# A change to a kernel

A Trainium2 kernel in raw Bass. Each change is traced through the code before it is run; then its result is given, and at the end why.

## The inputs

From the reference program:

~~~python
D_MODEL = 1024
BATCH = 1
SEQ = 512
DEPTH = 2
N_A = DEPTH // 2
N_B = DEPTH - N_A
PLE_DIM = 256
N_HEADS = 16
HEAD_DIM = 64
ROPE_DIM = 32
QK_DIM = HEAD_DIM + ROPE_DIM
Q_LORA = 384
KV_LORA = 256
MIX_WIDTH = N_HEADS * HEAD_DIM
MLA_IN = Q_LORA + KV_LORA + ROPE_DIM + MIX_WIDTH
SB_IN = 2 * MIX_WIDTH
ROPE_THETA = 10000.0
Q_BLOCK = 128
EPS = 1e-6
N_A_LAYERS = DEPTH // 2
N_B_LAYERS = DEPTH - N_A_LAYERS
CHUNK = 128
A_EXPAND = 2
A_WIDTH = A_EXPAND * D_MODEL
A_GROUPS = 16
A_GROUP_DIM = A_WIDTH // A_GROUPS
N_Q_HEADS = D_MODEL // HEAD_DIM
N_KV_HEADS = max(1, N_Q_HEADS // 8)
Q_PER_KV = N_Q_HEADS // N_KV_HEADS
B_WIDTH = N_Q_HEADS * HEAD_DIM
KV_WIDTH = N_KV_HEADS * HEAD_DIM
WINDOW = 128
EPS_2 = 1e-5
_drawn_inputs = setup_inputs
def setup_inputs(seed=0):
    out = dict(first_inputs(seed))
    for name, value in second_inputs(seed + 1).items():
        if name != "x":
            out[name + "_2"] = value
    return out
def setup_inputs(seed=0):
    import zlib
    import numpy as np
    out = dict(_drawn_inputs(seed))
    spreads = {}
    factors = {'mla_ln_g': 8.0,
     'mla_q_norm_g': 8.0,
     'mla_kv_norm_g': 8.0,
     'mla_q_head_g': 8.0,
     'mla_k_head_g': 8.0,
     'kv_ln_g': 8.0,
     'sb_ln_g': 8.0,
     'a_norm_g_2': 8.0,
     'a_ln_g_2': 31.36,
     'a_ln_b_2': 28.855,
     'a_bs_2': 8.0,
     'kv_norm_g_2': 23.258,
     'b_kv_2': 19.404,
     'b_norm_g_2': 21.512,
     'b_bq_2': 8.0,
     'b_sinks_2': 182.264,
     'final_norm_g_2': 20.359}
    for name, (base, spread) in spreads.items():
        noise = np.random.default_rng([zlib.crc32(name.encode()), seed]).standard_normal(out[name].shape)
        drawn = base * np.exp(spread * noise) if base else spread * noise
        out[name] = __import__('jax').numpy.asarray(drawn.astype(out[name].dtype))
    for name, factor in factors.items():
        out[name] = (out[name] * factor).astype(out[name].dtype)
    return out
~~~

## The kernel

This version passes the check below. Parts that the changes do not touch are left out, as marked.

~~~python
import numpy as np
from contextlib import ExitStack
import concourse.bass as bass
from concourse import mybir
F32 = mybir.dt.float32
F32R = mybir.dt.float32r
I32 = mybir.dt.int32
ALU = mybir.AluOpType
ACT = mybir.ActivationFunctionType
AX = mybir.AxisListType
P = 128
T = 512
MB = T // P
D = 1024
KD = D // P
HEADS = 16
PAIRS = HEADS // 2
HD = 64
ROPE = 32
# ... lines 20 to 23 left out
GROUPS = 16
# ... lines 25 to 27 left out
KEY_BANK = [(0, 0), (1, 0), (2, 0), (2, 256)]
KEY_COL = [0, 512, 896, 1152]
QRY_BANK = [(2, 0), (2, 128), (1, 0), (0, 0)]
QRY_COL = [0, 128, 384, 768]
TRI = 1280
def constants():
    i = np.arange(P)
    half = ROPE // 2
# ... lines 36 to 53 left out
    at, cols = 0, {}
    for name, a in parts.items():
        cols[name] = (at, at + a.shape[1])
        at += a.shape[1]
# ... lines 58 to 60 left out
        self.name, self.w, self.kt, self.groups, self.token_major = name, w, kt, groups, token_major
        self.acts, self.items = acts, items
        self.n = len(groups)
        self.lpg = (kt + 1) // 2
# ... lines 65 to 74 stand in the diff
        assert self.n - self.n0 == self.per, (self.n - self.n0, self.per)
        self.n, self.off = self.n0 + self.per * count, 0
def program(nc, ins, out, cols):
    ctx = ExitStack()
    with ctx:
        build(nc, ctx, ins, out, cols)
def build(nc, ctx, ins, out, cols):
    sems = {}
    def S(name):
        if name not in sems:
            sems[name] = ctx.enter_context(nc.semaphore(name))
        return sems[name]
    base = 16512
    at = [base]
# ... lines 89 to 95 left out
    a0h, a0l = keep("a0h", [P, KD, T], F32R), keep("a0l", [P, KD, T], F32R)
# ... lines 97 to 101 left out
    tmp = [keep(f"tmp{s}", [P, T]) for s in range(2)]
# ... lines 103 to 109 left out
    ident, keep_t, inv_mla = (cst[:, slice(*cols[n])] for n in ("ident", "keep_t", "inv_mla"))
    ident_r = keep("ident_r", [P, P], F32R)
    neg_tri_r = keep("neg_tri_r", [P, P], F32R)
    neg_one_r = keep("neg_one_r", [P, P], F32R)
    causal_r = keep("causal_r", [P, P], F32R)
    strict_r = keep("strict_r", [P, P], F32R)
    window_r = keep("window_r", [P, 2 * P], F32R)
    ones = keep("ones", [P, P])
# ... lines 118 to 125 left out
    def put(name, shape, kb, dt=F32, of=None):
        off = (R2 if of is None else of) + int(kb * 1024)
        assert of is not None or off + int(np.prod(shape[1:])) * 4 <= nc.sbuf_usable_end, name
        return nc.alloc_sbuf_tensor_at(name, shape, dt, offset=off)
    ps = [nc.alloc_psum_tensor(f"ps{b}", [P, T], F32) for b in range(8)]
# ... lines 131 to 141 left out
    pr = put("pr", [P, TRI], 0)
# ... lines 143 to 160 left out
    sp_h, sp_l = put("sp_h", [P, TRI], 20, F32R), put("sp_l", [P, TRI], 25, F32R)
    a_T = put("a_T", [P, TRI], 80)
    v_g = put("v_g", [P, GROUPS, MB, P], 0)
# ... lines 164 to 170 stand in the diff
    bq_tok = put("bq_tok", [P, MB, D], 32)
    bkv_tok = put("bkv_tok", [P, MB, KVW], 48)
    k_dup = put("k_dup", [P, MB, 2, 2 * HD], 52)
    k2T = put("k2T", [P, 2, T], 56)
    v_dup = put("v_dup", [P, 2, MB, P], 60)
# ... lines 176 to 182 stand in the diff
    out_tok = put("out_tok", [P, MB, D], 32)
    sm = [0]
    def little(*shape):
# ... lines 186 to 195 left out
    q_ss, k_ss = little(HEADS, MB), little(HEADS, MB)
    mx, nb, ssum, rsum, esink = little(MB), little(MB), little(MB), little(MB), little(MB)
    nb_w, ssum_w, es_w = ([little(MB) for _ in range(2)] for _ in range(3))
# ... lines 199 to 280 left out
    def _(sp_):
        sp_.dma_start(cst[:, :], ins["consts"][:, 0:ncst]).then_inc(S("cst_in"), 16)
        for m in range(MB):
            sp_.dma_start(x_tok[:, m, :], ins["x"][0, m * P:(m + 1) * P, :]).then_inc(S(f"x_in{m}"), 16)
# ... lines 285 to 306 left out
    def _(pe):
# ... lines 308 to 311 left out
        def group(L, g, i=None, bias=None):
            G = L.group0 + g
            banks = ps[4 * (G % 2):4 * (G % 2) + 4]
            if G >= 2:
                pe.wait_ge(S(group_read[G - 2][0]), group_read[G - 2][1] + (0 if i is None else 8 * i))
            w = L.groups[g][1]
            for k in range(L.kt):
                r = L.load0 + g * L.lpg + k // 2
                if k % 2 == 0:
                    pe.wait_ge(S("lo_ready"), (r + 1) + (0 if i is None else 2 * L.lpg * i))
# ... lines 322 to 335 left out
        def linear(name, bias=None):
# ... lines 337 to 344 left out
        def norm(r, G):
# ... lines 346 to 353 left out
            pe.matmul(bank[:, :], ones[:, :], sq[0][:, :], start=True, stop=True).then_inc(S("rstd_done"), 1)
# ... lines 355 to 358 left out
        pe.transpose(ps[7][:, 64:64 + MB], pos_f[:, :], ident[0:MB, 0:MB]).then_inc(S("gains_T"), 1)
# ... lines 360 to 373 left out
        G = lin["q_up"].group0
# ... lines 375 to 383 left out
        def to_T(s, ring, sem):
            for m in range(MB):
                t = pe.transpose(ps[7][0:QK, m * P:(m + 1) * P], ring[s][:, m, :], ident)
            t.then_inc(S(sem), 1)
        def mla_q(h, s):
            pe.wait_ge(S("qk_ring"), 2 * h + 2)
            if not (isinstance(h, int) and h == 0):
                pe.wait_ge(S("kT_ok"), h)
            to_T(s, q_ring, "qT_done")
        def mla_k(h, s):
            pe.wait_ge(S("qT_ok"), h + 1)
            to_T(s, k_ring, "kT_done")
# ... lines 396 to 417 stand in the diff
        def mla_values(h, pair, first):
            pe.wait_ge(S("pT_a"), h + 1)
            pe.wait_ge(S("pT_b"), h + 1)
            pe.wait_ge(S("v_ok"), pair + 1)
            if not first:
                pe.wait_ge(S("o_read"), h)
            for j in range(MB):
                t = pe.matmul(ps[6][:, j * P:T], v_pair[:, j, :], prT[:, KEY_COL[j]:KEY_COL[j] + T - j * P],
                              start=j == 0, stop=j == MB - 1, skip_group_check=True)
            t.then_inc(S("o_done"), 1)
        def mla_pair(i, first=False, last=False):
# ... lines 429 to 442 left out
        G = lin["kv_up"].group0
# ... lines 444 to 448 left out
        mla_pair(0, first=True)
# ... lines 450 to 492 left out
        def sb_values(h, s, pair):
            pe.wait_ge(S("a_done"), h + 1)
            pe.wait_ge(S("v2_ok"), pair + 1)
# ... lines 496 to 499 left out
        def sb_pair(i, first=False, last=False):
# ... lines 501 to 516 left out
        G = lin["sb_gate"].group0
# ... lines 518 to 521 left out
        sb_pair(0, first=True)
# ... lines 523 to 525 left out
        pe.wait_ge(S("o2_read"), HEADS - 2)
# ... lines 527 to 534 left out
        for g in range(GROUPS):
            t = pe.transpose(ps[4 * ((lin["g_v"].group0 + 1) % 2) + g // 4][:, (g % 4) * P:(g % 4 + 1) * P], ws_tok[:, g, :], ident)
            if g % 4 == 3:
                t.then_inc(S("ws_T"), 1)
        pe.wait_ge(S("ws_ok"), 4)
        linear("g_v")
# ... lines 541 to 547 stand in the diff
                pe.wait_ge(S("vr_ok"), g + 1)
# ... lines 549 to 557 stand in the diff
        pe.wait_ge(S("rows2_in"), 32)
        linear("b_kv", bias=bkv_row)
        linear("b_q", bias=bq_row)
        linear("b_gate")
# ... lines 562 to 568 stand in the diff
            t.then_inc(S("bqT_done" if e else "k2_T"), 1)
        pe.wait_ge(S("k2_ok"), 2)
        def win_scores(h, s, e):
            rows = slice(HD * s, HD * s + HD)
            for n in range(MB):
                bank, c = ps[2 * s + n // 2], (n % 2) * 256
                q = bqT[rows, n * P:(n + 1) * P]
                if n == 0:
                    pe.matmul(bank[:, P:2 * P], q, k2T[rows, e, 0:P], start=True, stop=False, skip_group_check=True)
                    pe.matmul(bank[:, P:2 * P], ident_r[:, :], window_r[:, P:2 * P], start=False, stop=True, skip_group_check=True)
                else:
                    pe.matmul(bank[:, c:c + 256], q, k2T[rows, e, (n - 1) * P:(n + 1) * P], start=n == 2, stop=False, skip_group_check=True)
# ... lines 581 to 619 stand in the diff
        for k in range(KD):
            pe.wait_ge(S("fin_ready"), k + 1)
            for m in range(MB):
                t = pe.transpose(ps[2 * m + k // 4][:, (k % 4) * P:(k % 4 + 1) * P], tmp[k % 2][:, m * P:(m + 1) * P], ident)
            t.then_inc(S("fin_T"), 1)
    @block.scalar
    def _(act):
        link = Chain(act, S("act_chain"))
        def split(r, i=None):
# ... lines 629 to 635 left out
            act.activation(w_hi[r % 2][:, 0:nk, 0:w], stage[r % 4][:, 0:nk, 0:w], ACT.Copy).then_inc(S("hi_ready"), 1)
        def hi(s):
            act.wait_ge(S("src_ready"), source(s))
            src, h, _ = parts(s)
            act.activation(h, src, ACT.Copy).then_inc(S("act_hi"), 1)
        def used(name):
            act.wait_ge(S("ring_used"), end_load(name))
        def group_done(L, g, i=None):
            act.wait_ge(S("ring_used"), L.load0 + (g + 1) * L.lpg + (0 if i is None else i * 2 * L.lpg))
# ... lines 645 to 671 left out
        def chunk(t, k):
            return t[:, k, :] if isinstance(k, int) else t[:, bass.ds(k, 1), :]
        def silu_gate(L, g, n, bank):
            act.activation(sg[:, 4 * g + n, :], bank[:, :], ACT.Silu).then_inc(S(L.read), 1)
        def copy_to(t, scale=1.0):
            def read(L, g, n, bank):
                act.activation(chunk(t, 4 * g + n), bank[:, :], ACT.Copy, scale=scale).then_inc(S(L.read), 1)
            return read
        def copy_rows(t):
            def read(L, g, n, bank):
                act.activation(t[:, n, g * T:(g + 1) * T], bank[:, :], ACT.Copy).then_inc(S(L.read), 1)
# ... lines 683 to 685 left out
        for t, name in ((neg_tri_r, "neg_tri"), (causal_r, "causal"), (strict_r, "strict_t"), (window_r, "window")):
            a, b = cols[name]
            act.activation(t[:, :], masks[:, a - m0:b - m0], ACT.Copy).then_inc(S("masks_ok"), 1)
        act.wait_ge(S("cst_in"), 16)
        act.activation(ident_r[:, :], ident, ACT.Copy).then_inc(S("masks_ok"), 1)
# ... lines 691 to 700 left out
        def latent_squares():
            act.wait_ge(S("mla_cq_read"), 8)
            for m in range(MB):
                for (a, b), to in (((0, Q_LORA), lat_ss[:, m:m + 1]), ((Q_LORA, Q_LORA + KV_LORA), lat_ss[:, MB + m:MB + m + 1]),
                                   ((Q_LORA + KV_LORA, 672), kr_ss[:, m, :])):
                    last = act.activation(lat_sq[:, m, a:b], proj[:, m, a:b], ACT.Square, accum_out=to)
            last.then_inc(S("lat_sq"), 1)
# ... lines 708 to 710 left out
        def q_read(L, g, n, bank):
            act.activation(q_tok[:, n, g * T:(g + 1) * T], bank[:, :], ACT.Copy).then_inc(S(L.read), 1)
        act.wait_ge(S("kr_ok"), 1)
        linear("q_up", q_read)
        def squares_tok(src, n, step):
            if step:
                act.wait_ge(S("tok_red"), step)
            act.activation(sq_tok[:, 0:n].rearrange("p (h d) -> p h d", h=HEADS), src, ACT.Square).then_inc(S("tok_sq"), 1)
        def q_squares(m):
            def do():
                if m == 0:
                    act.wait_ge(S("q_up_read"), 12)
                squares_tok(q_tok[:, m, :].rearrange("p (h d) -> p h d", h=HEADS), HEADS * QK, m)
            return do
        def kv_read(L, g, n, bank):
            act.activation(kv_tok[:, n, 4 * g:4 * g + 4, :], bank[:, :].rearrange("p (h d) -> p h d", h=4), ACT.Copy)\
               .then_inc(S(L.read), 1)
        linear("kv_up", kv_read, [q_squares(m) for m in range(MB)])
        act.wait_ge(S("kv_up_read"), 16)
        for m in range(MB):
            squares_tok(kv_tok[:, m, :, 0:HD], HEADS * HD, MB + m)
# ... lines 732 to 757 stand in the diff
            head_T(b, 1, "qT_done", qT, "q", "qT_ok")
            probs(a, 0, first)
            head_T(b, 1, "kT_done", kT, "k", "kT_ok")
            if not first:
                act.wait_ge(S("o_done"), a)
            hs = slice(2 * i, 2 * i + 2) if isinstance(i, int) else bass.ds(2 * i, 2)
            act.activation(v_pair[:, :, :].rearrange("p m (a d) -> p m a d", a=2), kv_tok[:, :, hs, HD:2 * HD], ACT.Copy)\
               .then_inc(S("v_ok"), 1)
            probs_T(a, first)
            if not first:
                o_hi(i - 1, a0h, "o_read", "o_mla")
            if not last:
# ... lines 770 to 776 left out
        mla_pair(0, first=True)
# ... lines 778 to 816 left out
        def kq_hi(i, first=False):
            if not first:
                act.wait_ge(S("z_done"), 2 * i)
            act.activation(kq_h[0][:, :], chunk(kT_sh, i), ACT.Copy).then_inc(S("kq_hi"), 1)
            act.activation(kq_h[1][:, :], chunk(qT_sb, i), ACT.Copy).then_inc(S("kq_hi"), 1)
        def soft(h, s, first=False):
# ... lines 823 to 829 left out
            act.activation(sp[s][:, :], sp[s][:, :], ACT.Ln, bias=1.0).then_inc(S("soft_done"), 1)
        def weights(h, s, first=False):
# ... lines 832 to 837 left out
        def sb_pair(i, first=False, last=False):
            a, b = 2 * i, 2 * i + 1
            soft(b, 1, first)
            if not last:
# ... lines 842 to 844 left out
            vs = v_sh[:, :, i * P:(i + 1) * P] if isinstance(i, int) else v_sh[:, :, bass.ds(i * P, P)]
            act.activation(v_pair2[:, :, :], vs, ACT.Copy).then_inc(S("v2_ok"), 1)
            weights(a, 0, first)
            if not first:
                o_hi(i - 1, a0h, "o2_read", "o_sb")
            if not last:
# ... lines 851 to 856 stand in the diff
        with act.Fori(1, PAIRS - 1) as i:
            link.begin(i, 1, 4)
            sb_pair(i)
        link.end(PAIRS - 2)
        sb_pair(PAIRS - 1, last=True)
        o_hi(PAIRS - 1, a0h, "o2_read", "o_sb")
# ... lines 863 to 866 left out
        def v_read(L, g, n, bank):
            gs = slice(4 * g, 4 * g + 4) if isinstance(g, int) else bass.ds(4 * g, 4)
            act.activation(v_g[:, gs, n, :], bank[:, :].rearrange("p (g d) -> p g d", g=4), ACT.Copy).then_inc(S(L.read), 1)
        def g_silu(L, g, n, bank):
            act.wait_ge(S("sgm_free"), 4 * g + n + 1)
            act.activation(sgm[n % 2][:, :], bank[:, :], ACT.Silu).then_inc(S(L.read), 1)
        linear("g_v", v_read)
# ... lines 874 to 886 stand in the diff
                    act.activation(buf[:, bass.ds(2 * i + s, 1), :], tmp[s][:, :], ACT.Copy).then_inc(S("act_hi"), 1)
        def x_square(r):
            def read(L, g, n, bank):
# ... lines 890 to 895 left out
        linear("b_kv", None, [hi_two("h_bq", t) for t in range(4)])
        linear("b_q", copy_rows(bq_tok))
        linear("b_gate", silu_gate)
# ... lines 899 to 931 stand in the diff
            for m in range(MB):
                act.activation(out_tok[:, m, h * T:(h + 1) * T], ps[2 * m + h][:, :], ACT.Copy).then_inc(S("out_ready"), 1)
    @block.vector
    def _(dve):
        link = Chain(dve, S("dve_chain"))
        def split(r, i=None):
# ... lines 938 to 940 left out
            dve.wait_ge(S("hi_ready"), r + 1 + (0 if i is None else 8 * i))
# ... lines 942 to 950 left out
        def group_done(L, g, i=None):
            dve.wait_ge(S("ring_used"), L.load0 + (g + 1) * L.lpg + (0 if i is None else i * 2 * L.lpg))
# ... lines 953 to 974 left out
        def chunk(t, k):
            return t[:, k, :] if isinstance(k, int) else t[:, bass.ds(k, 1), :]
        def add_square(r, k):
# ... lines 978 to 982 left out
            dve.tensor_tensor(acc[:, :], sq[0][:, :] if k == 1 else acc[:, :], sq[k % 2][:, :], ALU.add).then_inc(S("acc_done"), 1)
        def norm(r, eps, G):
            dve.wait_ge(S("norm_done"), r + 1)
            dve.tensor_scalar(nrm, ps[4 * (G % 2)][:, 0:MB], 1.0 / D, eps, ALU.mult, ALU.add).then_inc(S("nrm_in"), 1)
# ... lines 987 to 992 left out
        def normed(name, k):
            s = first_item[name] + k
            tmp_free(name, k)
            dve.scalar_tensor_tensor(tmp[s % 2][:, :], xT[:, k, :], gain(name, k), rstd[:, :], ALU.mult, ALU.mult)\
               .then_inc(S("src_ready"), 1)
# ... lines 998 to 1005 left out
        dve.memset(ones[:, :], 1.0).then_inc(S("ones_ok"), 1)
# ... lines 1007 to 1021 left out
        def angles():
# ... lines 1023 to 1037 left out
            dve.tensor_scalar(turns, turns, float(np.pi / 2), None, ALU.add).then_inc(S("angles"), 2)
# ... lines 1039 to 1067 left out
        def latent(k):
# ... lines 1069 to 1071 left out
            dve.tensor_scalar(tmp[s % 2][:, :], ps[k][:, :], gain("latent", k), None, ALU.mult).then_inc(S("src_ready"), 1)
        stream("latent", 5, latent)
        linear("q_up")
        def sums_tok(to, n, step):
            dve.wait_ge(S("tok_sq"), step + 1)
            dve.tensor_reduce(to, sq_tok[:, 0:n].rearrange("p (h d) -> p h d", h=HEADS), AX.X, ALU.add).then_inc(S("tok_red"), 1)
        def q_sums(m):
            sums_tok(q_ss[:, :, m], HEADS * QK, m)
            if m == MB - 1:
                dve.wait_ge(S("tok_red"), MB)
                dve.tensor_scalar(q_ss, q_ss, 1e-6 * QK, None, ALU.add).then_inc(S("q_ss_in"), 1)
        linear("kv_up", None, [(lambda m: lambda: q_sums(m))(m) for m in range(MB)])
        for m in range(MB):
            sums_tok(k_ss[:, :, m], HEADS * HD, MB + m)
        dve.wait_ge(S("tok_red"), 2 * MB)
        for m in range(MB):
            t = dve.tensor_scalar(k_ss[:, :, m], k_ss[:, :, m], kr_ss[:, m, :], None, ALU.add)
        link(t)
# ... lines 1090 to 1109 stand in the diff
                dve.wait_ge(S("o_done"), h)
            dve.tensor_copy(prT[:, T:T + 384], ps[4][:, 0:384])
            dve.tensor_copy(prT[:, T + 384:TRI], ps[5][:, 0:384]).then_inc(S("pT_b"), 1)
        def o_gate(h, s, pair, bank, done, read, name):
            dve.wait_ge(S(done), h + 1)
            dve.wait_ge(S("act_lo"), pair + first_item[name])
            rows = slice(HD * s, HD * s + HD)
            g = sg[rows, pair, :] if isinstance(pair, int) else sg[rows, bass.ds(pair, 1), :]
            dve.tensor_tensor(tmp[0][rows, :], bank[rows, :], g, ALU.mult).then_inc(S(read), 1)
        def o_lo(pair, h, l, name):
            dve.wait_ge(S("act_hi"), pair + (first_item[name] + 1))
            dve.tensor_tensor(chunk(l, pair), tmp[0][:, :], chunk(h, pair), ALU.subtract).then_inc(S("act_lo"), 1)
        def mla_pair(i, first=False):
            a, b = 2 * i, 2 * i + 1
            maxima(a)
            if not first:
                o_gate(a - 1, 1, i - 1, ps[6], "o_done", "o_read", "o_mla")
            normalize(a)
            probs_T(a, first)
            if not first:
                o_lo(i - 1, a0h, a0l, "o_mla")
            maxima(b)
            o_gate(a, 0, i, ps[6], "o_done", "o_read", "o_mla")
            normalize(b)
# ... lines 1134 to 1140 stand in the diff
        o_gate(HEADS - 1, 1, PAIRS - 1, ps[6], "o_done", "o_read", "o_mla")
        o_lo(PAIRS - 1, a0h, a0l, "o_mla")
        def extra_input(l):
            def make(k):
# ... lines 1145 to 1147 left out
                dve.tensor_copy(tmp[s % 2][:, :], ps[3 * k][:, :]).then_inc(S("src_ready"), 1)
            return make
        def add_out(l):
            def read(L, g, n, bank):
                k = 4 * g + n
                dve.tensor_tensor(xT[:, k, :], xT[:, k, :], bank[:, :], ALU.add).then_inc(S("src_ready"), 1)
# ... lines 1154 to 1156 left out
        def add_gated(r):
            def read(L, g, n, bank):
# ... lines 1159 to 1162 left out
                dve.tensor_tensor(xT[:, k, :], xT[:, k, :], sgm[k % 2][:, :], ALU.add).then_inc(S("x_new"), 1)
# ... lines 1164 to 1187 left out
        def kq_lo(i):
            dve.wait_ge(S("kq_hi"), 2 * i + 2)
            dve.tensor_tensor(kq_l[0][:, :], chunk(kT_sh, i), kq_h[0][:, :], ALU.subtract).then_inc(S("kq_ok"), 1)
            dve.tensor_tensor(kq_l[1][:, :], chunk(qT_sb, i), kq_h[1][:, :], ALU.subtract).then_inc(S("kq_ok"), 1)
        def soft(h, s, first=False):
# ... lines 1193 to 1200 left out
        def sb_pair(i, first=False, last=False):
# ... lines 1202 to 1212 left out
        sb_pair(0, first=True)
# ... lines 1214 to 1223 left out
        for q in range(4):
            dve.wait_ge(S("ws_T"), q + 1)
            bank = ps[4 * ((lin["g_v"].group0 + 1) % 2) + q]
            dve.tensor_tensor(wsT[:, 4 * q:4 * q + 4, :], bank[:, :].rearrange("p (g t) -> p g t", g=4),
                              keep_t.rearrange("p (o t) -> p o t", o=1).to_broadcast([P, 4, P]), ALU.mult).then_inc(S("ws_ok"), 1)
        def v_stats(L, g, n, bank):
            dve.wait_ge(S(L.read), 4 * g + (L.read0 + n + 1))
            dve.bn_stats(bn_st[:, n, bass.ds(g, 1), :], v_g[:, bass.ds(4 * g, 4), n, :]).then_inc(S("bn_done"), 1)
        linear("g_v", v_stats)
        dve.wait_ge(S("bn_done"), 4 * MB)
        for m in range(MB):
            t = dve.bn_aggr(bn_mv[:, m, :], bn_st[:, m, :, :])
            if m < 2:
                t.then_inc(S(("sgm_free", "sv_free")[m]), 2)
        link(t)
        dve.tensor_scalar(bn_rs, bn_mv[:, :, 1], 1e-5, None, ALU.add).then_inc(S("bn_in"), 1)
        dve.wait_ge(S("bn_ok"), 1)
        for m in range(MB):
            dve.tensor_scalar(v_g[:, :, m, :], v_g[:, :, m, :], bn_mv[:, m, 0:1], bn_rs[:, m:m + 1], ALU.subtract, ALU.mult)\
               .then_inc(S("v_n"), 1)
        def times_gate(L, g, n, bank):
            k = 4 * g + n
            dve.wait_ge(S(L.read), k + (L.read0 + 1))
            dve.tensor_tensor(chunk(ug, k), chunk(ug, k), sgm[n % 2][:, :], ALU.mult).then_inc(S("sgm_free"), 1)
# ... lines 1248 to 1265 stand in the diff
                dve.tensor_tensor(xT[:, k, :], xT[:, k, :], bank[:, :], ALU.add).then_inc(S("x_new"), 1)
                if k:
                    add_square(r, k - 1)
# ... lines 1269 to 1275 left out
        linear("b_gate")
        def win_maxima(h, s):
            dve.wait_ge(S("w_done"), h + 1)
# ... lines 1279 to 1307 stand in the diff
        for k in range(KD):
            if k >= 2:
                dve.wait_ge(S("fin_T"), k - 1)
            dve.scalar_tensor_tensor(tmp[k % 2][:, :], xT[:, k, :], gain("final", k), rstd[:, :], ALU.mult, ALU.mult)\
               .then_inc(S("fin_ready"), 1)
    @block.gpsimd
    def _(pool):
        link = Chain(pool, S("pool_chain"))
# ... lines 1316 to 1326 left out
        for name in ("mla_q_head_g", "mla_k_head_g"):
            pool.dma_start(gains_row[row:row + 1, 0:HD], ins[name][0:1, 0:HD]).then_inc(S("rows_in"), 16)
            row += 1
        pool.dma_start(pos_i[:, :], ins["positions"][0].rearrange("(m p) -> m p", p=P)).then_inc(S("pos_in"), 16)
        pool.dma_start(masks[:, :], ins["consts"][:, cols["neg_tri"][0]:cols["window"][1]]).then_inc(S("masks_in"), 16)
        for w, name in enumerate(("mla_q_head_g", "mla_k_head_g")):
            pool.dma_start(head_g[:, w, :], ins[name][0].partition_broadcast(P)).then_inc(S("head_in"), 16)
        def extra_input(l):
            pool.dma_start(p_tok[:, :, :], ins["p"][l, 0].rearrange("(m p) c -> p m c", p=P)).then_inc(S("p_in"), 16)
# ... lines 1336 to 1338 left out
        def rotate(to, src, w, add_sem):
# ... lines 1340 to 1342 left out
            pool.tensor_tensor(to, to, rope_b[0][:, :, :], ALU.add).then_inc(S(add_sem), 1)
# ... lines 1344 to 1350 left out
        def mla_head(h, s, first=False):
# ... lines 1352 to 1366 left out
        with pool.Fori(1, PAIRS) as i:
            link.begin(i, 1, 4)
            for s in range(2):
                mla_head(2 * i + s, s)
        link.end(PAIRS - 1)
# ... lines 1372 to 1374 left out
        pool.wait_ge(S("kq_ok"), HEADS)
        pool.dma_start(ws_tok[:, :, :], ins["a_ws_2"][0].rearrange("g t s -> t g s")).then_inc(S("ws_in"), 16)
        pool.wait_ge(S("o2_read"), HEADS)
        pool.dma_start(ln_g[:, :], ins["a_ln_g_2"][0].partition_broadcast(P)).then_inc(S("ln_in"), 16)
# ... lines 1379 to 1385 stand in the diff
            pool.wait_ge(S("v_n"), m + 1)
            v = v_g[:, :, m, :]
# ... lines 1388 to 1393 stand in the diff
        pool.dma_start(bq_row[:, :], ins["b_bq_2"][0:1, :]).then_inc(S("rows2_in"), 16)
        pool.dma_start(sink[:, :], ins["b_sinks_2"][0].partition_broadcast(P)).then_inc(S("sink_in"), 16)
        for t, name in ((cos2, "cos2"), (sin2, "sin2")):
            pool.dma_start(t[:, :, :].rearrange("p m d -> p (m d)"), ins["consts"][:, cols[name][0]:cols[name][1]])\
                .then_inc(S("rot_in"), 16)
        root(nrm, MB, "nrm_in", 4, "nrm_ok")
        def rotate_pair(src):
            r = bqr[:, :, :].rearrange("p m (e d) -> p m e d", e=2)
            t = bq_t[:, :, :].rearrange("p m (e d) -> p m e d", e=2)
            def table(x, a, b):
                return x[:, :, a:b].unsqueeze(2).to_broadcast([P, MB, 2, b - a])
            pool.tensor_tensor(r, src, table(cos2, 0, HD), ALU.mult)
            pool.tensor_tensor(t[:, :, :, 0:32], src[:, :, :, 32:HD], table(sin2, 0, 32), ALU.mult)
            link(pool.tensor_tensor(t[:, :, :, 32:HD], src[:, :, :, 0:32], table(sin2, 32, HD), ALU.mult))
# ... lines 1408 to 1410 left out
        r, t = rotate_pair(bkv_tok[:, :, 0:P].rearrange("p m (e d) -> p m e d", e=2))
        for half in range(2):
            pool.tensor_tensor(k_dup[:, :, :, half * HD:(half + 1) * HD], r, t, ALU.add).then_inc(S("kv_dup"), 1)
# ... lines 1414 to 1421 stand in the diff
            pool.wait_ge(S("bqT_done"), i + 1)
            r, t = rotate_pair(bq_tok[:, :, bass.ds(i * P, P)].rearrange("p m (e d) -> p m e d", e=2))
            pool.tensor_tensor(bqr[:, :, :], bqr[:, :, :], bq_t[:, :, :], ALU.add).then_inc(S("bq_ok"), 1)
        link.end(PAIRS)
        root(nrm, MB, "nrm_in", 5, "nrm_ok")
_INS = ["x", "p", "positions", "mla_ln_g", "mla_w_in", "mla_q_norm_g", "mla_kv_norm_g", "mla_w_q_up", "mla_w_kv_up", "mla_q_head_g",
        "mla_k_head_g", "mla_w_out", "kv_ln_g", "w_kv_shared", "sb_ln_g", "sb_w_in", "sb_w_out", "ple_w_proj", "ple_w_gate",
        "a_norm_g_2", "a_w_in_2", "a_ln_g_2", "a_ln_b_2", "a_ws_2", "a_bs_2", "a_w_out_2", "kv_norm_g_2", "w_kv_2", "b_kv_2",
        "b_norm_g_2", "b_w_in_2", "b_bq_2", "b_sinks_2", "b_w_out_2", "final_norm_g_2"]
def kernel(**inputs):
# ... lines 1432 to 1437 left out
    ins = {name: nc.dram_tensor(f"in_{name}", a.shape, mybir.dt.from_np(a.dtype), kind="ExternalInput").ap() for name, a in arrays.items()}
# ... lines 1439 to 1442 left out
~~~

## The check

Each version is built for the chip and then run in the instruction-level simulator with its race detector on. The run must end, and the outputs must be finite and agree with the reference within bounds. A version can fail by a data race, a semaphore race, a deadlock, NaN or inf, wrong values, a read of memory that it has not written, or a refusal by the build. The simulator fills memory that was never written with NaN and refuses most reads of bytes that still belong to an earlier tile.

## Change 1, to the kernel above

~~~diff
--- before.py
+++ after.py
@@ -65,10 +65,14 @@
 class Chain:
     def __init__(self, eng, sem):
         self.eng, self.sem, self.n, self.off = eng, sem, 0, 0
-    def __call__(self, ins):
+    def mark(self, ins):
         ins.then_inc(self.sem, 1)
         self.n += 1
-        self.eng.wait_ge(self.sem, self.n + self.off)
+        return self.n
+    def wait(self, n):
+        self.eng.wait_ge(self.sem, n + self.off)
+    def __call__(self, ins):
+        self.wait(self.mark(ins))
     def begin(self, i, first, per):
         self.n0, self.per, self.off = self.n, per, (i - first) * per
     def end(self, count):
@@ -164,7 +168,7 @@
     ug = put("ug", [P, GROUPS, T], 32)
     wsT = put("wsT", [P, GROUPS, P], 64)
     ws_tok = put("ws_tok", [P, GROUPS, P], 72)
-    bs_row = put("bs_row", [1, GROUPS * P], 72)
+    bs_all = put("bs_all", [P, GROUPS, P], 72)
     v_ring = [put(f"v_ring{s}", [P, MB, P], 80 + 2 * s) for s in range(2)]
     ln_g, ln_b = put("ln_g", [P, GW], 0, of=SG), put("ln_b", [P, GW], 8, of=SG)
     y1h, y1l = put("y1h", [P, KD, T], 32, F32R), put("y1l", [P, KD, T], 0, F32R)
@@ -176,7 +180,8 @@
     bqr = put("bqr", [P, MB, P], 68)
     bq_t = put("bq_t", [P, MB, P], 70)
     bqT = put("bqT", [P, T], 72)
-    pw, pwT = put("pw", [P, MB, 256], 74), put("pwT", [P, MB, 256], 78)
+    pw = [put(f"pw{s}", [P, MB, 256], (74, 0)[s]) for s in range(2)]
+    pwT = [put(f"pwT{s}", [P, MB, 256], (78, 4)[s]) for s in range(2)]
     bkv_row, bq_row = put("bkv_row", [1, KVW], 82), put("bq_row", [1, D], 0, of=SGM)
     cos2, sin2 = put("cos2", [P, MB, HD], 83), put("sin2", [P, MB, HD], 84)
     sink = put("sink", [P, HEADS], 85)
@@ -396,22 +401,22 @@
         def mla_scores(h, s, first):
             pe.wait_ge(S("kT_ok"), h + 1)
             if not first:
-                pe.wait_ge(S("exp_done"), h)
-            for j in range(MB):
+                pe.wait_ge(S("exp_done"), MB * h)
+            for j in reversed(range(MB)):
                 b, c = QRY_BANK[j]
                 n = (j + 1) * P
                 pe.matmul(ps[b][:, c:c + n], qT[s][0:QK, j * P:(j + 1) * P], kT[s][0:QK, 0:n],
-                          start=j != 1, stop=False, skip_group_check=True)
-                t = pe.matmul(ps[b][:, c + j * P:c + n], ident_r[:, :], causal_r[:, :], start=False, stop=True, skip_group_check=True)
-            t.then_inc(S("s_done"), 1)
+                          start=j != 0, stop=False, skip_group_check=True)
+                pe.matmul(ps[b][:, c + j * P:c + n], ident_r[:, :], causal_r[:, :], start=False, stop=True, skip_group_check=True)\
+                    .then_inc(S("s_done"), 1)
         def mla_probs_T(h, first):
-            pe.wait_ge(S("p_ready"), h + 1)
             if not first:
                 pe.wait_ge(S("pT_a"), h)
                 pe.wait_ge(S("pT_b"), h)
-            for j in range(MB):
-                b, c = KEY_BANK[j]
-                for q in range(j, MB):
+            for n, q in enumerate(reversed(range(MB))):
+                pe.wait_ge(S("p_ready"), MB * h + (n + 1))
+                for j in range(q + 1):
+                    b, c = KEY_BANK[j]
                     t = pe.transpose(ps[3 + b][:, c + (q - j) * P:c + (q - j + 1) * P],
                                      pr[:, QRY_COL[q] + j * P:QRY_COL[q] + (j + 1) * P], ident)
             t.then_inc(S("pT_done"), 1)
@@ -541,7 +546,6 @@
         linear("g_u")
         linear("g_g")
         pe.wait_ge(S("g_read"), 56)
-        pe.wait_ge(S("bs_in"), 16)
         with pe.Fori(0, GROUPS // 2) as i:
             for s in range(2):
                 g = 2 * i + s
@@ -549,9 +553,8 @@
                 pe.wait_ge(S("src_ready"), g + (source(first_item["y"]) - 2))
                 bank = ps[s]
                 for c in range(MB):
-                    pe.matmul(bank[:, c * P:(c + 1) * P], v_ring[s][:, c, :], wsT[:, bass.ds(g, 1), :], start=c == 0, stop=False, skip_group_check=True)
-                for c in range(MB):
-                    t = pe.matmul(bank[:, c * P:(c + 1) * P], ones[0:1, :], bs_row[0:1, bass.ds(g * P, P)], start=False, stop=True, skip_group_check=True)
+                    t = pe.matmul(bank[:, c * P:(c + 1) * P], v_ring[s][:, c, :], wsT[:, bass.ds(g, 1), :],
+                                  start=c == 0, stop=c == MB - 1, skip_group_check=True)
                 t.then_inc(S("sv_free"), 1)
         linear("g_out")
         norm(3, lin["b_kv"].group0)
@@ -562,7 +565,7 @@
         G = lin["b_gate"].group0
         for n in (G, G + 1):
             pe.wait_ge(S(group_read[n][0]), group_read[n][1])
-        pe.wait_ge(S("kv_dup"), 3)
+        pe.wait_ge(S("kv_dup"), 4)
         for e in range(2):
             for m in range(MB):
                 t = pe.transpose(ps[e][:, m * P:(m + 1) * P], k_dup[:, m, e, :], ident)
@@ -581,39 +584,58 @@
                     t = pe.matmul(bank[:, c:c + 256], ident_r[:, :], window_r[:, :], start=False, stop=True, skip_group_check=True)
             t.then_inc(S("w_done"), 1)
         def win_probs_T(s):
-            banks = (ps[4], ps[5]) if s == 0 else (ps[0], ps[1])
             for j in range(MB):
-                bank, c = banks[j // 2], (j % 2) * 256
-                t = pe.transpose(bank[:, c:c + P], pw[:, j, P:2 * P], ident)
+                bank, c = ps[4 + j // 2], (j % 2) * 256
+                t = pe.transpose(bank[:, c:c + P], pw[s][:, j, P:2 * P], ident)
                 if j < MB - 1:
-                    t = pe.transpose(bank[:, c + P:c + 2 * P], pw[:, j + 1, 0:P], ident)
+                    t = pe.transpose(bank[:, c + P:c + 2 * P], pw[s][:, j + 1, 0:P], ident)
             t.then_inc(S("wT_done"), 1)
-        def win_values(s, e):
+        def win_values(h, s, e, first=False):
+            pe.wait_ge(S("pwT_ok"), h + 1)
+            if not first:
+                pe.wait_ge(S("ow_read"), h)
             for j in range(MB):
                 n = min(256, T - j * P)
-                t = pe.matmul(ps[6 + s][:, j * P:j * P + n], v_dup[:, e, j, :], pwT[:, j, 0:n],
+                t = pe.matmul(ps[6][:, j * P:j * P + n], v_dup[:, e, j, :], pwT[s][:, j, 0:n],
                               start=j == 0, stop=j == MB - 1, skip_group_check=True)
             t.then_inc(S("ow_done"), 1)
-        for e in range(2):
-            with pe.Fori(4 * e, 4 * e + 4) as i:
-                a, b = 2 * i, 2 * i + 1
-                pe.wait_ge(S("bq_ok"), i + 1)
-                for m in range(MB):
-                    t = pe.transpose(ps[4][:, m * P:(m + 1) * P], bqr[:, m, :], ident)
-                t.then_inc(S("bqT_done"), 1)
-                pe.wait_ge(S("bqT_ok"), i + 1)
-                win_scores(a, 0, e)
-                win_scores(b, 1, e)
-                pe.wait_ge(S("pw_ok"), a + 1)
-                win_probs_T(0)
-                pe.wait_ge(S("pwT_ok"), a + 1)
-                pe.wait_ge(S("ow_read"), a + 1)
-                win_values(0, e)
-                pe.wait_ge(S("pw_ok"), b + 1)
-                win_probs_T(1)
-                pe.wait_ge(S("pwT_ok"), b + 1)
-                pe.wait_ge(S("ow_read"), b + 1)
-                win_values(1, e)
+        def win_q(i):
+            pe.wait_ge(S("bq_ok"), i + 1)
+            if not (isinstance(i, int) and i == 0):
+                pe.wait_ge(S("bqT_ok"), i)
+            for m in range(MB):
+                t = pe.transpose(ps[7][:, m * P:(m + 1) * P], bqr[:, m, :], ident)
+            t.then_inc(S("bqT_done"), 1)
+        def win_pair(i, before, e, after):
+            a, b = 2 * i, 2 * i + 1
+            if before is not None:
+                pe.wait_ge(S("wexp_done"), a)
+            win_scores(b, 1, e)
+            if after is not None:
+                win_q(i + 1)
+            if before is not None:
+                win_values(a - 1, 1, before)
+            pe.wait_ge(S("pw_ok"), a + 1)
+            win_probs_T(0)
+            if after is not None:
+                pe.wait_ge(S("bqT_ok"), i + 2)
+                pe.wait_ge(S("wexp_done"), a + 1)
+                win_scores(a + 2, 0, after)
+            win_values(a, 0, e, first=before is None)
+            pe.wait_ge(S("pw_ok"), b + 1)
+            win_probs_T(1)
+        win_q(0)
+        pe.wait_ge(S("bqT_ok"), 1)
+        win_scores(0, 0, 0)
+        win_pair(0, None, 0, 0)
+        with pe.Fori(1, 3) as i:
+            win_pair(i, 0, 0, 0)
+        win_pair(3, 0, 0, 1)
+        win_pair(4, 0, 1, 1)
+        with pe.Fori(5, 7) as i:
+            win_pair(i, 1, 1, 1)
+        win_pair(7, 1, 1, None)
+        win_values(HEADS - 1, 1, 1)
         pe.wait_ge(S("act_lo"), first_item["o_b"] + 8)
         linear("b_out")
         norm(4, lin["b_out"].group0 + 2)
@@ -732,26 +754,25 @@
         def head_T(h, s, sem, to, g, ok):
             act.wait_ge(S(sem), h + 1)
             if not (isinstance(h, int) and h < 2):
-                act.wait_ge(S("s_done"), h - 1)
+                act.wait_ge(S("s_done"), MB * (h - 1))
             act.activation(to[s][0:QK, :], ps[7][0:QK, :], ACT.Identity, scale=gain(g, 0, QK)).then_inc(S(ok), 1)
         def probs(h, s, first=False):
-            act.wait_ge(S("nb_done"), h + 1)
             if not first:
                 act.wait_ge(S("pT_done"), h)
-            for j in range(MB):
+            for r, j in enumerate(reversed(range(MB))):
+                act.wait_ge(S("nb_done"), MB * h + (r + 1 if j > 1 else MB))
                 b, c = QRY_BANK[j]
                 n = (j + 1) * P
                 scale = q_ss[:, h, j:j + 1] if isinstance(h, int) else q_ss[:, bass.ds(h, 1), j]
-                t = act.activation(pr[:, QRY_COL[j]:QRY_COL[j] + n], ps[b][:, c:c + n], ACT.Exp, bias=nb[:, j:j + 1],
-                                   scale=scale, accum_out=ssum[:, j:j + 1])
-            t.then_inc(S("exp_done"), 1)
+                act.activation(pr[:, QRY_COL[j]:QRY_COL[j] + n], ps[b][:, c:c + n], ACT.Exp, bias=nb[:, j:j + 1],
+                               scale=scale, accum_out=ssum[:, j:j + 1]).then_inc(S("exp_done"), 1)
         def probs_T(h, first=False):
             act.wait_ge(S("pT_done"), h + 1)
             if not first:
                 act.wait_ge(S("o_done"), h)
             act.activation(prT[:, 0:T], ps[3][:, :], ACT.Copy).then_inc(S("pT_a"), 1)
-        def o_hi(pair, buf, sem, name, bias=0):
-            act.wait_ge(S(sem), 2 * pair + (2 + bias))
+        def o_hi(pair, buf, sem, name):
+            act.wait_ge(S(sem), 2 * pair + 2)
             act.activation(chunk(buf, pair), tmp[0][:, :], ACT.Copy).then_inc(S("act_hi"), 1)
         def mla_pair(i, first=False, last=False):
             a, b = 2 * i, 2 * i + 1
@@ -851,6 +872,7 @@
                 soft(a + 2, 0)
             weights(b, 1)
         used("sh_v")
+        act.preload_act_table_set("natural_log_exp_and_others")
         kq_hi(0, first=True)
         soft(0, 0, first=True)
         sb_pair(0, first=True)
@@ -874,13 +896,8 @@
         linear("g_u", copy_to(ug))
         linear("g_g", g_silu)
         used("g_g")
-        act.wait_ge(S("v_done"), 2 * MB)
         for half, buf in ((0, a0h), (1, y1h)):
             with act.Fori(0, GROUPS // 4) as i:
-                for s in range(2):
-                    g = 2 * i + (s + 8 * half)
-                    act.wait_ge(S("sv_free"), g + 1)
-                    act.activation(v_ring[s][:, :, :], v_g[:, bass.ds(g, 1), :, :], ACT.Copy).then_inc(S("vr_ok"), 1)
                 for s in range(2):
                     g = 2 * i + (s + 8 * half)
                     act.wait_ge(S("src_ready"), g + source(first_item["y"]))
@@ -899,33 +916,47 @@
         for e in range(2):
             act.wait_ge(S("bqT_done" if e else "k2_T"), 1)
             act.activation(k2T[:, e, :], ps[e][:, :], ACT.Copy).then_inc(S("k2_ok"), 1)
+        def win_q(i, first=False):
+            act.wait_ge(S("bqT_done"), i + 2)
+            if not first:
+                act.wait_ge(S("w_done"), 2 * i)
+            act.activation(bqT[:, :], ps[7][:, :], ACT.Copy, scale=HD ** -0.5).then_inc(S("bqT_ok"), 1)
         def win_probs(h, s):
             act.wait_ge(S("wnb_done"), h + 1)
+            if not (isinstance(h, int) and h < 2):
+                act.wait_ge(S("wT_done"), h - 1)
             for n in range(MB):
                 a = P if n == 0 else 0
                 c = (n % 2) * 256
-                act.activation(pw[:, n, a:256], ps[2 * s + n // 2][:, c + a:c + 256], ACT.Exp, bias=nb_w[s][:, n:n + 1],
+                act.activation(pw[s][:, n, a:256], ps[2 * s + n // 2][:, c + a:c + 256], ACT.Exp, bias=nb_w[s][:, n:n + 1],
                                accum_out=ssum_w[s][:, n:n + 1])
             act.activation(es_w[s], es_w[s], ACT.Exp).then_inc(S("wexp_done"), 1)
         def win_probs_T(h, s):
             act.wait_ge(S("wT_done"), h + 1)
-            if s:
-                act.wait_ge(S("ow_done"), h)
-            b = (4, 5) if s == 0 else (0, 1)
-            flat = pwT[:, :, :].rearrange("p j c -> p (j c)")
-            act.activation(flat[:, 0:T], ps[b[0]][:, :], ACT.Copy)
-            act.activation(flat[:, T:T + 384], ps[b[1]][:, 0:384], ACT.Copy).then_inc(S("pwT_ok"), 1)
+            if not (isinstance(h, int) and h < 2):
+                act.wait_ge(S("ow_done"), h - 1)
+            flat = pwT[s][:, :, :].rearrange("p j c -> p (j c)")
+            act.activation(flat[:, 0:T], ps[4][:, :], ACT.Copy)
+            act.activation(flat[:, T:T + 384], ps[5][:, 0:384], ACT.Copy).then_inc(S("pwT_ok"), 1)
+        def win_pair(i, first=False, last=False):
+            a, b = 2 * i, 2 * i + 1
+            if not last:
+                win_q(i + 1)
+            win_probs(b, 1)
+            if not first:
+                o_hi(i - 1, a0h, "ow_read", "o_b")
+            win_probs_T(a, 0)
+            if not last:
+                win_probs(a + 2, 0)
+            win_probs_T(b, 1)
         used("b_gate")
-        for e in range(2):
-            with act.Fori(4 * e, 4 * e + 4) as i:
-                a, b = 2 * i, 2 * i + 1
-                act.wait_ge(S("bqT_done"), i + 2)
-                act.activation(bqT[:, :], ps[4][:, :], ACT.Copy, scale=HD ** -0.5).then_inc(S("bqT_ok"), 1)
-                win_probs(a, 0)
-                win_probs_T(a, 0)
-                win_probs(b, 1)
-                win_probs_T(b, 1)
-                o_hi(i, a0h, "ow_read", "o_b", 2)
+        win_q(0, first=True)
+        win_probs(0, 0)
+        win_pair(0, first=True)
+        with act.Fori(1, PAIRS - 1) as i:
+            win_pair(i)
+        win_pair(PAIRS - 1, last=True)
+        o_hi(PAIRS - 1, a0h, "ow_read", "o_b")
         linear("b_out", x_square(4))
         for h in range(2):
             act.wait_ge(S("fin_T"), 4 * h + 4)
@@ -1090,20 +1121,25 @@
         dve.tensor_scalar(k_ss, k_ss, 1.0 / QK, 1e-6, ALU.mult, ALU.add).then_inc(S("k_ss_in"), 1)
         dve.wait_ge(S("q_ss_ok"), 1)
         def maxima(h):
-            dve.wait_ge(S("s_done"), h + 1)
-            for j in range(MB):
+            def scaled(j, n):
+                link.wait(n)
+                scale = q_ss[:, h, j:j + 1] if isinstance(h, int) else q_ss[:, bass.ds(h, 1), j]
+                dve.scalar_tensor_tensor(nb[:, j:j + 1], mx[:, j:j + 1], -1.0, scale, ALU.mult, ALU.mult).then_inc(S("nb_done"), 1)
+            last = None
+            for r, j in enumerate(reversed(range(MB))):
                 b, c = QRY_BANK[j]
-                t = dve.tensor_reduce(mx[:, j:j + 1], ps[b][:, c:c + (j + 1) * P], AX.X, ALU.max)
-            link(t)
-            scale = q_ss[:, h, :] if isinstance(h, int) else q_ss[:, bass.ds(h, 1), :]
-            dve.scalar_tensor_tensor(nb, mx, -1.0, scale, ALU.mult, ALU.mult).then_inc(S("nb_done"), 1)
+                dve.wait_ge(S("s_done"), MB * h + (r + 1 if j > 1 else MB))
+                n = link.mark(dve.tensor_reduce(mx[:, j:j + 1], ps[b][:, c:c + (j + 1) * P], AX.X, ALU.max))
+                if last:
+                    scaled(*last)
+                last = (j, n)
+            scaled(*last)
         def normalize(h):
-            dve.wait_ge(S("exp_done"), h + 1)
-            link(dve.reciprocal(rsum, ssum))
-            for j in range(MB):
+            for r, j in enumerate(reversed(range(MB))):
+                dve.wait_ge(S("exp_done"), MB * h + (r + 1))
+                link(dve.reciprocal(rsum[:, j:j + 1], ssum[:, j:j + 1]))
                 at = slice(QRY_COL[j], QRY_COL[j] + (j + 1) * P)
-                t = dve.tensor_scalar(pr[:, at], pr[:, at], rsum[:, j:j + 1], None, ALU.mult)
-            t.then_inc(S("p_ready"), 1)
+                dve.tensor_scalar(pr[:, at], pr[:, at], rsum[:, j:j + 1], None, ALU.mult).then_inc(S("p_ready"), 1)
         def probs_T(h, first=False):
             dve.wait_ge(S("pT_done"), h + 1)
             if not first:
@@ -1134,7 +1170,7 @@
             probs_T(b)
         mla_pair(0, first=True)
         with dve.Fori(1, PAIRS - 1) as i:
-            link.begin(i, 1, 4)
+            link.begin(i, 1, 16)
             mla_pair(i)
         link.end(PAIRS - 2)
         mla_pair(PAIRS - 1)
@@ -1248,18 +1284,24 @@
         linear("g_u")
         linear("g_g", times_gate)
         dve.wait_ge(S("sgm_free"), 2 + GROUPS)
+        dve.wait_ge(S("bs_in"), 16)
         for half, (bh, bl) in ((0, (a0h, a0l)), (1, (y1h, y1l))):
             with dve.Fori(0, GROUPS // 4) as i:
+                link.begin(i, 0, 2)
                 for s in range(2):
                     g = 2 * i + (s + 8 * half)
                     dve.wait_ge(S("sv_free"), g + 3)
                     dve.wait_ge(S("act_lo"), g + (first_item["y"] - 1))
-                    dve.tensor_tensor(tmp[s][:, :], ps[s][:, :], chunk(ug, g), ALU.mult).then_inc(S("src_ready"), 1)
+                    bias = bs_all[:, bass.ds(g, 1), :].to_broadcast([P, MB, P])
+                    link(dve.tensor_tensor(tmp[s][:, :].rearrange("p (c t) -> p c t", c=MB),
+                                           ps[s][:, :].rearrange("p (c t) -> p c t", c=MB), bias, ALU.add))
+                    dve.tensor_tensor(tmp[s][:, :], tmp[s][:, :], chunk(ug, g), ALU.mult).then_inc(S("src_ready"), 1)
                 for s in range(2):
                     g = 2 * i + (s + 8 * half)
                     dve.wait_ge(S("act_hi"), g + (first_item["y"] + 1))
                     at = bass.ds(2 * i + s, 1)
                     dve.tensor_tensor(bl[:, at, :], tmp[s][:, :], bh[:, at, :], ALU.subtract).then_inc(S("act_lo"), 1)
+            link.end(GROUPS // 4)
         def add_x(r):
             def read(L, g, n, bank):
                 k = 4 * g + n
@@ -1279,29 +1321,37 @@
             dve.tensor_reduce(mx[:, 0:1], ps[2 * s][:, P:256], AX.X, ALU.max)
             dve.tensor_reduce(mx[:, 1:2], ps[2 * s][:, 256:512], AX.X, ALU.max)
             link(dve.tensor_reduce(mx[:, 2:4], ps[2 * s + 1][:, :].rearrange("p (n c) -> p n c", n=2), AX.X, ALU.max))
-            link(dve.tensor_scalar(nb_w[s], mx, sink[:, bass.ds(h, 1)], -1.0, ALU.max, ALU.mult))
-            dve.tensor_scalar(es_w[s], nb_w[s], sink[:, bass.ds(h, 1)], None, ALU.add).then_inc(S("wnb_done"), 1)
+            link(dve.tensor_scalar(nb_w[s], mx, (sink[:, h:h + 1] if isinstance(h, int) else sink[:, bass.ds(h, 1)]), -1.0, ALU.max, ALU.mult))
+            dve.tensor_scalar(es_w[s], nb_w[s], (sink[:, h:h + 1] if isinstance(h, int) else sink[:, bass.ds(h, 1)]), None, ALU.add).then_inc(S("wnb_done"), 1)
         def win_normalize(h, s):
             dve.wait_ge(S("wexp_done"), h + 1)
             link(dve.tensor_tensor(ssum_w[s], ssum_w[s], es_w[s], ALU.add))
             link(dve.reciprocal(ssum_w[s], ssum_w[s]))
             for n in range(MB):
                 a = P if n == 0 else 0
-                t = dve.tensor_scalar(pw[:, n, a:256], pw[:, n, a:256], ssum_w[s][:, n:n + 1], None, ALU.mult)
+                t = dve.tensor_scalar(pw[s][:, n, a:256], pw[s][:, n, a:256], ssum_w[s][:, n:n + 1], None, ALU.mult)
             t.then_inc(S("pw_ok"), 1)
         dve.wait_ge(S("sink_in"), 16)
-        for e in range(2):
-            with dve.Fori(4 * e, 4 * e + 4) as i:
-                link.begin(i, 4 * e, 8)
-                a, b = 2 * i, 2 * i + 1
-                win_maxima(a, 0)
-                win_maxima(b, 1)
-                win_normalize(a, 0)
-                o_gate(a, 0, i, ps[6], "ow_done", "ow_read", "o_b")
-                win_normalize(b, 1)
-                o_gate(b, 1, i, ps[7], "ow_done", "ow_read", "o_b")
-                o_lo(i, a0h, a0l, "o_b")
-            link.end(4)
+        def win_pair(i, first=False, last=False):
+            a, b = 2 * i, 2 * i + 1
+            win_normalize(a, 0)
+            win_maxima(b, 1)
+            if not first:
+                o_gate(a - 1, 1, i - 1, ps[6], "ow_done", "ow_read", "o_b")
+                o_lo(i - 1, a0h, a0l, "o_b")
+            if not last:
+                win_maxima(a + 2, 0)
+            win_normalize(b, 1)
+            o_gate(a, 0, i, ps[6], "ow_done", "ow_read", "o_b")
+        win_maxima(0, 0)
+        win_pair(0, first=True)
+        with dve.Fori(1, PAIRS - 1) as i:
+            link.begin(i, 1, 8)
+            win_pair(i)
+        link.end(PAIRS - 2)
+        win_pair(PAIRS - 1, last=True)
+        o_gate(HEADS - 1, 1, PAIRS - 1, ps[6], "ow_done", "ow_read", "o_b")
+        o_lo(PAIRS - 1, a0h, a0l, "o_b")
         linear("b_out", add_x(4))
         add_square(4, KD - 1)
         norm(4, 1e-5, lin["b_out"].group0 + 2)
@@ -1379,7 +1429,8 @@
         pool.dma_start(ln_b[:, :], ins["a_ln_b_2"][0].partition_broadcast(P)).then_inc(S("ln_in"), 16)
         root(nrm, MB, "nrm_in", 3, "nrm_ok")
         pool.wait_ge(S("ws_T"), 4)
-        pool.dma_start(bs_row[:, :], ins["a_bs_2"].rearrange("o g t -> o (g t)")).then_inc(S("bs_in"), 16)
+        pool.dma_start(bs_all[:, :, :].rearrange("p g t -> p (g t)"), ins["a_bs_2"][0].rearrange("g t -> (g t)").partition_broadcast(P))\
+            .then_inc(S("bs_in"), 16)
         root(bn_rs, MB, "bn_in", 1, "bn_ok")
         pool.wait_ge(S("ln_in"), 32)
         for m in range(MB):
@@ -1388,6 +1439,12 @@
             pool.tensor_tensor(v, v, ln_g[:, :].rearrange("p (g d) -> p g d", g=GROUPS), ALU.mult).then_inc(S("v_done"), 1)
             pool.wait_ge(S("v_done"), 2 * m + 1)
             pool.tensor_tensor(v, v, ln_b[:, :].rearrange("p (g d) -> p g d", g=GROUPS), ALU.add).then_inc(S("v_done"), 1)
+        pool.wait_ge(S("v_done"), 2 * MB)
+        with pool.Fori(0, GROUPS // 2) as i:
+            for s in range(2):
+                g = 2 * i + s
+                pool.wait_ge(S("sv_free"), g + 1)
+                pool.tensor_copy(v_ring[s][:, :, :], v_g[:, bass.ds(g, 1), :, :]).then_inc(S("vr_ok"), 1)
         pool.wait_ge(S("sv_free"), 2 + GROUPS)
         pool.dma_start(bkv_row[:, :], ins["b_kv_2"].rearrange("(o n) -> o n", o=1)).then_inc(S("rows2_in"), 16)
         pool.wait_ge(S("sgm_free"), 2 + GROUPS)
@@ -1414,8 +1471,8 @@
         for half in range(2):
             pool.tensor_copy(v_dup[:, :, :, half * HD:(half + 1) * HD].rearrange("p e m d -> p m e d"),
                              bkv_tok[:, :, P:KVW].rearrange("p m (e d) -> p m e d", e=2))\
-                .then_inc(S(("ow_read", "kv_dup")[half]), 2 - half)
-        pool.wait_ge(S("kv_dup"), 3)
+                .then_inc(S("kv_dup"), 1)
+        pool.wait_ge(S("kv_dup"), 4)
         pool.wait_ge(S("b_q_read"), 8)
         with pool.Fori(0, PAIRS) as i:
             link.begin(i, 0, 1)
~~~

### Trace

**Step 1. Inventory, in diff order.**
- Chain: `mark`/`wait` split out of `__call__`.
- Layout: `bs_row` [1,2048] becomes `bs_all` [P,16,128] at 72. `pw`, `pwT` become two buffers each, at 74/0 and 78/4.
- PE MLA: `mla_scores` and `mla_probs_T` run blocks in reverse. `s_done`, `exp_done`, `p_ready`, `nb_done` count 4 per head.
- PE gated layer: `bs_in` wait and bias matmul removed. `kv_dup` wait 3 becomes 4.
- PE window: loop pipelined. Query transpose in ps[7], probability transposes in ps[4..5], values in ps[6].
- ACT: `head_T`, `probs`, `o_hi` counts; table preload; `v_ring` copies removed; window pipeline.
- DVE: `maxima`, `normalize`, link counts 16, 2 and 8; bias add; window pipeline.
- Pool: broadcast bias DMA, `v_ring` copies, `v_dup` increments.

**Step 2. Score banks.** QRY_BANK puts j=3 in bank 0, j=2 in bank 1, j=1 in bank 2 columns 128..383, j=0 in bank 2 columns 0..127. Does `start=j != 0` lose data? On bank 2, j=1 comes first and clears the bank's bits. j=0 then finds clear bits and overwrites, and its mask matmul adds. The Trainium skill's PSUM page says a non-first matmul overwrites where the bit is clear. The values hold.

**Step 3. Are bank 2 reads concurrent with writes?** `s_done` is 4h+1 after j=3, 4h+2 after j=2, 4h+4 after j=0. DVE waits `MB * h + (r + 1 if j > 1 else MB)`: 4h+1 for bank 0, 4h+2 for bank 1, 4h+4 for both bank 2 blocks. ACT waits `nb_done` at 4h+1, 4h+2, then 4h+4 twice, so its bank 2 reads follow both DVE reductions. Head h's scores wait `exp_done` ≥ 4h, all exps of head h-1. No pair shares a bank.

**Step 4. DVE chain in `maxima`.** Reduce j=3 is mark 1, reduce j=2 is mark 2, then `link.wait(1)`, then `nb` for j=3. Each `mx` column is waited on before it is read. Marks: 4 in maxima and 4 in normalize, times two heads = 16, equal to `link.begin(i, 1, 16)`; the assertion holds. `nb` of head h+1 is written after `normalize(h)` waited `exp_done` 4h+4, so ACT has finished with the old values.

**Step 5. `pr`, `ssum`.** Block columns 0, 128, 384, 768 with widths 128, 256, 384, 512 are disjoint, so ACT writing j=2 while DVE scales j=3 is safe. `p_ready` reaches 4h+1 for q=3, and PE transposes q=3 first. Target columns: j=0 512, j=1 384, j=2 256, j=3 from 256 in bank 5; same as before. ACT rewrites `pr` and `ssum` after `pT_done` ≥ h, which needs all four `p_ready` of head h-1. `head_T` for head h waits `MB * (h - 1)`, which is head h-2 complete, the last user of slot s. Closed.

**Step 6. Bias.** The old matmul added bs[g,t] to every row and chunk c. The new operand `bs_all[:, bass.ds(g, 1), :].to_broadcast([P, MB, P])` gives the same over (c,t). Bytes: 72..80 KiB, `ws_tok`'s place; Pool waits `ws_T` ≥ 4 before the DMA, and `v_ring` begins at 80. DVE waits `bs_in` 16 before the loop. The matmuls start only at c=0, and other columns overwrite on clear bits. The in-place multiply follows `link(...)`; two links per trip match `begin(i, 0, 2)`, `end(4)`. `src_ready` sits on the multiply, after the ps[s] read, so PE's wait for item g-2 still protects the bank.

**Step 7. `v_ring` on Pool.** Both operands are in SBUF, legal for Pool. `v_done` ≥ 8 covers the last `ln_b` add. g=0 and 1 need `sv_free` 1 and 2, met by DVE's +2. g=2 needs 3, after PE's g=0. g=15 needs 16, after g=13. PE waits `vr_ok` ≥ g+1. In half 1 `y1l` overwrites v_g groups 0..7. DVE's `sv_free` ≥ 11 for g=8 means PE consumed copy 8, so Pool has read groups 0..8. ACT's dropped `v_done` wait goes with its dropped reads. The operand shapes [P,4,128] and [P,1,4,128] are the same pair ACT took. The builder's rule for Pool is unseen, although DVE ops here mix `chunk(ug, k)` [P,1,T] with [P,T].

**Step 8. `kv_dup`.** Two k copies and two v copies give 4, so PE and Pool waits of 4 are met. `ow_read` now starts at 0 and `o_hi` drops its bias of 2.

**Step 9. New buffers at 0..8 KiB.** Does `pw[1]`/`pwT[1]` hit live data? Printed tenants are `pr`, `v_g` and `y1l`, all finished by then. Any hidden b_q/b_gate operand there is past its last PE read when ACT passes `used("b_gate")`. Other puts are left out.

**Step 10. Window, pair 0.** `bqT_done` is 1 from k2T. `win_q(0)` makes it 2, and ACT waits 2. Scores 0 use banks 0,1 after `k2_ok` 2; scores 1 use banks 2,3. `win_q(1)` needs `bq_ok` 2, and Pool needs `bqT_done` 2. It also needs `bqT_ok` 1, so ps[7] is free. ACT's second bqT copy waits `bqT_done` 3 and `w_done` 2, so both heads used the old bqT. PE waits `pw_ok` 1, transposes (`wT_done` 1), waits `bqT_ok` 2 and `wexp_done` 1, and issues scores 2. Values 0 need `pwT_ok` 1: ACT gives it after probs 1, whose `wnb_done` 2 needs only `w_done` 2. DVE's maxima(2) needs `w_done` 3, issued before values 0. No cycle.

**Step 11. Window, pair 1.** Scores 3 wait `wexp_done` ≥ 2, so banks 2,3 are free. Values 1 wait `pwT_ok` 2 and `ow_read` 1; then probs_T(2) reuses banks 4,5 safely. DVE's o_lo(0) needs ACT's o_hi(0), which follows probs 3, needing `wnb_done` 4, issued before DVE's o_gate(1). Chain: 2+2+2+2 = 8, as declared. `pw[0]` for head 2 waits `wT_done` 1; `pwT[0]` waits `ow_done` 1. `ssum_w[0]` and `es_w[0]` are rewritten after head 0's scaling.

**Step 12. Group switch and end.** Pair 3 issues scores 8 with `after`=1; pair 4 issues values 7 with `before`=0 and values 8 with e=1. Pair 7 skips query 8 and scores 16. Values 15 need `pwT_ok` 16 and `ow_read` 15, from o_gate(14). The tail o_gate, o_hi and o_lo give eight `act_lo`; PE waits for eight. ps[6] serves every head under `ow_read`, and v_dup fills both row halves.

**Step 13. Preload.** The set holds exp and ln, which `soft` uses. The Trainium skill does not say how this builder call behaves.

**Step 14. Weighing.** No race, cycle or wrong index was found. The riskiest new access is `pw[1]` at 0..4 KiB, closed by `used("b_gate")` for matmul operands; next is banks 4,5 shared by both heads, closed by `pe.wait_ge(S("pwT_ok"), h + 1)` in `win_values`. Remaining doubt lies in left-out lines and the preload call. The forecast is a pass.

Verdict before the run: it passes the check (chance of passing: 86 in 100).

### Result

The version passed the check.

## Why change 1 passed

A near version failed with a data race:

~~~text
PsumBankConflict: PSUM bank conflict (core 0): DVE READ(ps2) and the earlier PE WRITE(ps2) both use PSUM bank 2, partitions 0-31, and nothing orders them: the earlier instruction is PE instruction #663 and engine DVE is only synchronized with PE instructions through #661.
Prior Instruction I-1447 :  PE Matmult out=[dt.float32@ps2_set:[[512, 128], [1, 128]]] in=[dt.float32r@causal_r_73_set:[[128, 128], [1, 128]], dt.float32r@ident_r_70_set:[[128, 128], [1, 128]]] start_tensor_calc=False stop_tensor_calc=True tile_size=(128, 128) tile_position=(0, 0)  update:S[s_done]++1
[cut]
~~~

From that version to this one:

~~~diff
--- before.py
+++ after.py
@@ -761,5 +761,5 @@
                 act.wait_ge(S("pT_done"), h)
             for r, j in enumerate(reversed(range(MB))):
-                act.wait_ge(S("nb_done"), MB * h + (r + 1))
+                act.wait_ge(S("nb_done"), MB * h + (r + 1 if j > 1 else MB))
                 b, c = QRY_BANK[j]
                 n = (j + 1) * P
@@ -1129,5 +1129,5 @@
             for r, j in enumerate(reversed(range(MB))):
                 b, c = QRY_BANK[j]
-                dve.wait_ge(S("s_done"), MB * h + (r + 1))
+                dve.wait_ge(S("s_done"), MB * h + (r + 1 if j > 1 else MB))
                 n = link.mark(dve.tensor_reduce(mx[:, j:j + 1], ps[b][:, c:c + (j + 1) * P], AX.X, ALU.max))
                 if last:
~~~

Query blocks 1 and 0 share `ps[2]`: `QRY_BANK` gives `(2, 128)` and `(2, 0)`. `mla_scores` now increments `s_done` once per block in the order 3, 2, 1, 0, so `s_done` = 4h+3 means block 1 is ready while PE may still write block 0 in the same bank. Different columns do not help. The Trainium skill's PSUM page says that two engines on one bank and quadrant collide, whatever the columns.

DVE is kept off the bank by `MB * h + (r + 1 if j > 1 else MB)` on `s_done`. Blocks 3 and 2 have banks of their own and may start at 4h+1 and 4h+2; both bank 2 reductions wait for 4h+4. The near version waited `MB * h + (r + 1)`. Its message shows a DVE read of ps2 against PE #663, a causal-mask matmul, with DVE synchronized only through #661. Likely #661 is block 1's mask and #663 is block 0's.

The same form stands on `nb_done`. `maxima` issues block 0's reduction before `scaled` for block 1, and that `scaled` waits only for block 1's mark. But the increment to 4h+3 sits on that `scaled`, which DVE issues behind both reductions, so at 4h+3 ACT's Exp would already follow them. At 4h+4 both reductions are complete. That half alone is not run.

On a chip. No chip run of this version is shown, and a pass in the simulator leaves that open.

The trace in hindsight. The forecast was right. Step 3 decided it: it gives bank 2 waits of 4h+4 on both `s_done` and `nb_done`, exactly the two lines that differ from the near version. Step 10 is false where it says that "`wnb_done` 2 needs only `w_done` 2". In DVE's `win_pair(0)`, `win_normalize(a, 0)` stands before `win_maxima(b, 1)` and waits `wexp_done` ≥ 1, which ACT's `win_probs(0, 0)` gives earlier, so there is still no cycle. Step 14 ranked `pw[1]` as the riskiest access, though the near run points at bank 2. Step 9 rested partly on left-out puts, step 7 on the builder's unseen shape rule and step 13 on the unseen preload call. The pass settles these for the build and simulator only.

To carry over. When a per-head semaphore is split into per-block increments so that readers may start early, check which blocks share a PSUM bank. Every read of a shared bank must be ordered with each other engine's write or read in the same bank and quadrant, for example by waiting for the last write, even at disjoint columns.
